# A change to a kernel

A Trainium2 kernel in Tile. Each change is traced through the code before it is run; then its result is given, and at the end why.

## The inputs

From the reference program:

~~~python
D_MODEL = 1024
BATCH = 1
SEQ = 256
DEPTH = 2
DEC_BATCH = 8
DEC_SEQ = 4
PAST_LEN = 2048
PAGE_SIZE = 128
N_MIXERS = 2
N_LRU_LAYERS = (DEPTH + 1) // 2
N_CONF_LAYERS = DEPTH // 2
D_RNN = (D_MODEL * 5) // 4
N_RNN_HEADS = 10
RNN_HEAD_DIM = D_RNN // N_RNN_HEADS
LRU_CONV_W = 4
LRU_C = 8.0
D_CONF = D_MODEL
CONF_CONV_W = 31
N_PEER_HEADS = 8
N_KEYS = 128
N_EXPERTS = N_KEYS * N_KEYS
D_KEY = 256
HALF_KEY = D_KEY // 2
TOPK_HALF = 16
TOPK = 16
PEER_BLOCK = 256
DEEPNORM_ALPHA = (2 * DEPTH) ** 0.25
DEEPNORM_BETA = (8 * DEPTH) ** -0.25
LN_EPS = 1e-5
kernel_name = "hybrid_rglru_conformer_peer_step"
~~~

The reference program's inputs, by name, type and shape:

~~~text
x_prompt: float32 [1, 256, 1024]
x_sample: float32 [8, 4, 1024]
state_lru_h: float32 [1, 8, 1280]
state_lru_conv: float32 [1, 8, 3, 1280]
state_conf_conv: float32 [1, 8, 30, 1024]
c_prompt: float32 [1, 1024]
c_sample: float32 [8, 1024]
w_ada: float32 [2, 1024, 6144]
b_ada: float32 [2, 6144]
ln_mix_g: float32 [2, 1024]
ln_mix_b: float32 [2, 1024]
ln_ffn_g: float32 [2, 1024]
ln_ffn_b: float32 [2, 1024]
lru_w_in: float32 [1, 1024, 2560]
lru_conv_w: float32 [1, 4, 1280]
lru_conv_b: float32 [1, 1280]
lru_w_a: float32 [1, 10, 128, 128]
lru_b_a: float32 [1, 1280]
lru_w_i: float32 [1, 10, 128, 128]
lru_b_i: float32 [1, 1280]
lru_lambda: float32 [1, 1280]
lru_w_out: float32 [1, 1280, 1024]
conf_w_pw1: float32 [1, 1024, 2048]
conf_b_pw1: float32 [1, 2048]
conf_dw_w: float32 [1, 31, 1024]
conf_dw_b: float32 [1, 1024]
conf_ln_g: float32 [1, 1024]
conf_ln_b: float32 [1, 1024]
conf_w_pw2: float32 [1, 1024, 1024]
conf_b_pw2: float32 [1, 1024]
peer_w_q: float32 [2, 1024, 2048]
peer_keys: float32 [2, 8, 2, 128, 128]
peer_u: float32 [2, 16384, 1024]
peer_v: float32 [2, 16384, 1024]
~~~

## The kernel

This version passes the check below. Parts that the changes do not touch are left out, as marked.

~~~python
# ... lines 1 to 5 stand in the diff
F32 = mybir.dt.float32
F32R = mybir.dt.float32r
F16 = mybir.dt.float16
I32 = mybir.dt.int32
U32 = mybir.dt.uint32
AF = mybir.ActivationFunctionType
ALU = mybir.AluOpType
PSUM = bass.MemoryType.PSUM
AX = mybir.AxisListType
# ... lines 15 to 20 stand in the diff
NL = 4
DR = 1280
HR = 10
NE = 16384
ALPHA = float(4 ** 0.25)
# ... lines 26 to 39 left out
RING = 82
# ... lines 41 to 43 left out
WS = 36
WP = 288
WU = WP + NB * WS
# ... lines 47 to 49 left out
LL = 1
IL = (1, 1)
IA = (1, 3, 5, 7)
CC = 1
TS = [[[], []], [[], [(0, 4)]], [[], [(0, 4), (1, 4)]]] + [[[], [(k - 2, 4), (k - 1, 4)]] for k in range(3, 7)] + [[[], [(5, 4), (6, 8)]]]
# ... lines 55 to 61 stand in the diff
FA = [2, 2, 2, 2]
FB = [9,10,8,7]
FD = 1
LA = 4
G4C = 11
# ... lines 67 to 78 left out
VD = 2
FT = (3, 5, 7)
PM = 0
VO = (0, 2, 4, 6, 1, 3, 5, 7)
RH = 3
# ... lines 84 to 91 stand in the diff
CHUNKS = [(0, J1), (J1, J2), (J2, 128)]
def _fm(a):
    a = np.asarray(a)
    c = a.shape[-1]
    a = a.reshape(-1, c // 128, 128)
    return a.transpose(2, 0, 1).reshape(128, -1)
def pack(inp):
    g = {k: np.asarray(v) for k, v in inp.items()}
    cc = np.ascontiguousarray
    out = {}
    tok = np.concatenate([g["x_prompt"].reshape(NP, D), g["x_sample"].reshape(NS, D)], 0)
    out["xT"] = cc(tok.T.reshape(KT, 128, N).transpose(1, 0, 2))
    c = np.concatenate([g["c_prompt"], g["c_sample"]], 0)
    out["cT"] = cc(c.T.reshape(KT, 128, 9).transpose(1, 0, 2))
    out["wada"] = cc(g["w_ada"].reshape(2, 4, 2, 128, 12, 512).transpose(0, 4, 1, 3, 2, 5))
    dwq = np.zeros((32, 8, 4, 32), np.float32)
    dwq[:31] = g["conf_dw_w"][0].reshape(31, 8, 4, 32)
    dwq = dwq.reshape(8, 4, 8, 4, 32).transpose(1, 4, 2, 0, 3)
    parts = {
# ... lines 111 to 117 left out
        "h0": cc(g["state_lru_h"][0].reshape(NB, HR, 128).transpose(2, 1, 0)).reshape(128, -1),
        "conv0": cc(g["state_lru_conv"][0].reshape(NB, 3, HR, 128).transpose(3, 2, 0, 1)).reshape(128, -1),
    }
    out["fv"] = cc(np.concatenate([parts[n] for n, _ in FV_SPEC], 1))
    cv = np.zeros((128, KT, NB, WS), np.float32)
    cv[..., :30] = g["state_conf_conv"][0].reshape(NB, 30, KT, 128).transpose(3, 2, 0, 1)
    out["cconv0"] = cv
    def blocks(w):
# ... lines 126 to 128 left out
    out["w0"] = cc(np.concatenate([blocks(g["lru_w_in"][0]), blocks(g["lru_w_out"][0])], 0))
    out["w1"] = cc(np.concatenate([blocks(g["conf_w_pw1"][0]).reshape(2, 8, 128, 8, 128).transpose(
        1, 0, 2, 3, 4).reshape(16, 128, 8, 128), blocks(g["conf_w_pw2"][0])], 0))
    out["wq"] = cc(np.stack([blocks(g["peer_w_q"][l]) for l in range(2)]))
    out["wg"] = cc(np.stack([g["lru_w_a"][0], g["lru_w_i"][0]]).transpose(2, 1, 0, 3))
    out["keys"] = cc(g["peer_keys"].reshape(2, 16, 128, 128).transpose(0, 3, 1, 2))
    u = g["peer_u"]
# ... lines 136 to 148 stand in the diff
    c16[:, 128:384] = np.repeat(np.arange(128), 2)
    c16[:, 384:640] = np.repeat(np.array(START), 16)
    c16[:, 640:896] = np.repeat(np.array([0] + ROWLEN[:15]), 16)
    c16[:, 896:] = np.repeat(np.arange(16), 16)
    out["c16"] = c16
    return out
OUTS = {"yT": ((128, KT, N), "float32"), "hT": ((128, HR, 9), "float32"), "lcT": ((128, HR, 27), "float32"),
        "ccT": ((128, KT, WU - NP), "float32")}
def unpack(r):
    y = np.asarray(r["yT"]).transpose(2, 1, 0).reshape(N, D)
    h = np.asarray(r["hT"]).transpose(2, 1, 0).reshape(9, DR)
    lc = np.asarray(r["lcT"]).transpose(2, 1, 0).reshape(9, 3, DR)
    w = np.asarray(r["ccT"])
    ws = w[:, :, WP - NP:].reshape(128, KT, NB, WS)[..., 4:34]
    cv = np.concatenate([w[:, :, None, :30], ws], 2).transpose(2, 3, 1, 0).reshape(9, 30, D)
    cc = np.ascontiguousarray
    return (cc(y[:NP]).reshape(1, NP, D), cc(y[NP:]).reshape(NB, NL, D),
            cc(h[:1]).reshape(1, 1, DR), cc(lc[:1]).reshape(1, 1, 3, DR), cc(cv[:1]).reshape(1, 1, 30, D),
            cc(h[1:]).reshape(1, NB, DR), cc(lc[1:]).reshape(1, NB, 3, DR), cc(cv[1:]).reshape(1, NB, 30, D))
# ... lines 168 to 170 left out
def interleave(gens):
    gens = list(gens)
    while gens:
        gens = [g for g in gens if next(g, "end") != "end"]
class Stream:
# ... lines 176 to 181 left out
        self.raw = {}
        self.hl = {}
    def _load(self):
# ... lines 185 to 187 left out
        r = K.sp.tile([128, 1024], F32, name="raw", tag="raw", bufs=RAWB)
        src, idx = self.items[i][:2]
        nc.sync.dma_start(r, src[idx])
        self.raw[i] = r
    def _split(self):
# ... lines 193 to 195 left out
        while self.load_n <= min(i + RAWB - 1, len(self.items) - 1):
            self._load()
        r = self.raw.pop(i)
# ... lines 199 to 201 left out
        h = K.sp.tile([128, 8, 128], F32R, name="wh", tag="wh", bufs=3)
        lo = K.sp.tile([128, 8, 128], F32R, name="wl", tag="wl", bufs=3)
        hf, lf = h.rearrange("p a b -> p (a b)"), lo.rearrange("p a b -> p (a b)")
        nc.scalar.copy(hf, r)
        nc.vector.tensor_sub(lf, r, hf.bitcast(F32))
        self.hl[i] = (h, lo)
    def ahead(self, n):
        while self.split_n < min(self.use_n + n, len(self.items)):
            self._split()
    def next(self, src, idx, look=2):
        i = self.use_n
        self.use_n += 1
        assert self.items[i][0] is src and self.items[i][1] == idx, (i, self.items[i][1], idx)
        while self.split_n <= min(i + look, len(self.items) - 1):
            self._split()
        return self.hl.pop(i)
def peer_order():
    order = [("u", j) for j in range(RING)]
    u, v = RING, 0
    while v < 128:
# ... lines 222 to 227 left out
class Kern:
    def __init__(self, tc, A, dbg=None):
        self.tc, self.nc, self.A, self.dbg = tc, tc.nc, A, dbg or {}
    def build(self, stop=None):
        tc, nc, A = self.tc, self.nc, self.A
        with ExitStack() as ctx:
            self.cp = ctx.enter_context(tc.tile_pool(name="cp", bufs=1))
            self.sp = ctx.enter_context(tc.tile_pool(name="sp", bufs=1))
            self.ps = ctx.enter_context(tc.tile_pool(name="ps", bufs=1, space=PSUM))
            self.dp = ctx.enter_context(tc.tile_pool(name="dp", bufs=1, space=bass.MemoryType.DRAM))
            ctx.enter_context(tc.manual_schedule())
            self.setup()
            for l in range(2):
                self.l = l
                with tc.tile_pool(name=f"mx{l}", bufs=1) as self.bp:
                    self.g4b = (6, G4C)[l]
                    self.qb = 1
                    self.fvt = self.bp.tile([128, NFV - NFL], F32, name="fvt")
                    if l:
                        nc.gpsimd.dma_start(self.fvt, A["fv"][:, NFL:])
                    else:
                        nc.sync.dma_start(self.fvt[:, :30], A["fv"][:, NFL:NFL + 30])
                    if l == 0:
# ... lines 251 to 255 left out
                        nc.sync.dma_start(self.fvt[:, 30:], A["fv"][:, NFL + 30:])
                    if l == 0:
                        self.lru()
                    else:
                        self.conf()
                    if stop == ("mix", l):
# ... lines 262 to 268 stand in the diff
                if stop == ("peer", l):
                    nc.sync.dma_start(A["yT"], self.x)
                    break
    def fv(self, name, i=None, n=1):
        o, c = FVO[name]
        t, o = (self.fvl, o) if o < NFL else (self.fvt, o - NFL)
        if i is None:
            return t[:, o:o + c]
# ... lines 277 to 287 stand in the diff
        self.c16 = cp.tile([128, 1152], F16, name="c16")
        self.ident16 = self.c16[:, :128]
        self.iota2 = self.c16[:, 128:384].rearrange("p (n t) -> p n t", t=2)
        self.thr = self.c16[:, 384:640].rearrange("p (a r) -> p a r", r=16)
        self.dst = self.c16[:, 640:896].rearrange("p (a r) -> p a r", r=16)
        self.io16 = self.c16[:, 896:1152].rearrange("p (a r) -> p a r", r=16)
        nc.gpsimd.dma_start(self.x, A["xT"])
        self.epst = cp.tile([128, 16], F32, name="eps")
        nc.vector.memset(self.epst[:, 0:1], EPS)
        nc.vector.memset(self.epst[:, 1:2], EPS / ALPHA ** 2)
        self.mod = [cp.tile([128, 48, 9], F32, name=f"mod{l}") for l in range(2)]
        self.aH = cp.tile([128, KT, N], F32R, name="aH")
        self.aL = cp.tile([128, KT, N], F32R, name="aL")
        items = [(A["w0"], i, i not in SPLIT0 and i < 20) for i in range(30)]
        for l in range(2):
            if l == 1:
                items += [(A["w1"], i, False) for i in range(24)]
            items += [(A["wq"][l], i, False) for i in range(16)]
            self_ut, self_vt = A["ut"][l], A["vt"][l]
# ... lines 307 to 311 left out
    def wnext(self, look=2):
        src, idx = self.items[self.si][:2]
        self.si += 1
        return self.stream.next(src, idx, look)
    def ada_setup(self):
        nc, A = self.nc, self.A
        cT = self.bp.tile([128, KT, 9], F32, name="cT")
        nc.sync.dma_start(cT, A["cT"])
        self.cS = self.cp.tile([128, KT, 32], F32, name="cS")
# ... lines 321 to 323 left out
        nc.vector.scalar_tensor_tensor(t, t, 1.0, cT, op0=ALU.add, op1=ALU.mult)
        nc.vector.tensor_scalar(self.cS[:, :, :9], t, 0.5, None, op0=ALU.mult)
    def ada(self, parts, look, eng=None, pre=()):
        nc, A = self.nc, self.A
# ... lines 328 to 336 left out
        tiles = []
        def load(i):
            l, b, _, _, _, kp, g, _, _ = jobs[i]
            if i < len(pre):
                w = pre[i]
            else:
                w = self.bp.tile([128, 2, 512], F32, name="adaw", tag="g4k", bufs=self.g4b)
            eng.dma_start(w, A["wada"][l, 4 * b + g, kp])
# ... lines 345 to 350 left out
        for i, (l, b, k0, k1, q, kp, g, st, sp) in enumerate(jobs):
            if st and q == 0:
                pt = self.ps.tile([128, 512], F32, name="adap", tag="g", bufs=2)
            if i + look < len(jobs):
                load(i + look)
            w = tiles.pop(0)
            for kk in range(2):
                nc.tensor.matmul(pt[32 * q:32 * q + 32], self.cS[:, 2 * kp + kk, :], w[:, kk],
                                 start=st and kk == 0, stop=sp and kk == 1,
                                 skip_group_check=True)
            if sp and q == 3:
                if l:
                    yield 0
                sb = self.bp.tile([128, 512], F32, name="adas", tag="g4k", bufs=self.g4b)
                nc.scalar.copy(sb, pt)
# ... lines 366 to 371 left out
    def ada_end(self, l, b, k0, sb, half=False):
        nc, ps = self.nc, self.ps
# ... lines 374 to 383 left out
        for j0, j1 in ((8, 16), (32, 40)):
# ... lines 385 to 393 left out
    def modulate(self, l, hm):
# ... lines 395 to 397 left out
        for k0 in range(0, KT, 2):
# ... lines 399 to 403 left out
            nc.vector.tensor_mul(ts, self.x[:, k0:k0 + 2, NP:].rearrange("p k (b l) -> p k b l", l=NL),
                                 m[:, sc + k0:sc + k0 + 2, 1:9][:, :, :, None].to_broadcast([128, 2, NB, NL]))
            nc.vector.tensor_add(ts, ts,
                                 m[:, sh + k0:sh + k0 + 2, 1:9][:, :, :, None].to_broadcast([128, 2, NB, NL]))
    def mm3(self, pt, w, k_list, ah, al, n0, n1, first, last):
        nc = self.nc
        h, lo = w
        for i, (kb, ka) in enumerate(k_list):
            f = first and i == 0
            e = last and i == len(k_list) - 1
            nc.tensor.matmul(pt, h[:, kb], ah[:, ka, n0:n1], start=f, stop=False)
            nc.tensor.matmul(pt, h[:, kb], al[:, ka, n0:n1], start=False, stop=False)
            nc.tensor.matmul(pt, lo[:, kb], ah[:, ka, n0:n1], start=False, stop=e)
    def proj(self, act=None, tag="mm"):
        pt = self.ps.tile([128, N], F32, name="prj", tag=tag, bufs=2 if tag == "mm" else 4)
# ... lines 419 to 422 left out
        else:
            self.mm3(pt, w, [(k, k) for k in range(KT)], self.aH, self.aL, 0, N, True, True)
        return pt
    def proj3(self, ll=0):
        ws = [self.wnext() for _ in range(3)]
        pts = [self.ps.tile([128, N], F32, name="prj3", tag="acc", bufs=4) for _ in range(3)]
        mm = self.nc.tensor.matmul
        for kk in range(KT + max(LAGS) + ll):
            for (h, lo), pt, k in zip(ws, pts, [kk - g for g in LAGS]):
                if 0 <= k < KT:
                    mm(pt, h[:, k], self.aH[:, k], start=k == 0, stop=False)
                    mm(pt, lo[:, k], self.aH[:, k], start=False, stop=False)
                if 0 <= k - ll < KT:
                    mm(pt, h[:, k - ll], self.aL[:, k - ll], start=False, stop=k - ll == KT - 1)
        return pts
    def ln_begin(self):
        self.zsum = self.bp.tile([128, N], F32, name="zsum", tag="q", bufs=self.qb)
        return self.ps.tile([128, N], F32, name="mean", tag="mm", bufs=2)
# ... lines 441 to 447 left out
    def ln_norm(self, mean, z, zc, fill=None):
        nc, ps = self.nc, self.ps
        v = nc.vector
        nc.scalar.preload_act_table_set("natural_log_exp_and_others")
        var = ps.tile([128, N], F32, name="var", tag="mm", bufs=2)
        if fill:
            fill(FA[self.nln])
        for k0, k1 in ((0, 2), (2, 4), (4, 6), (6, 8)):
            v.tensor_sub(zc[:, k0:k1], z[:, k0:k1], mean[:, None, :].to_broadcast([128, k1 - k0, N]))
# ... lines 457 to 459 left out
        for k in list(range(VD)) + list(range(VD, KT, 2)):
            nc.tensor.matmul(var, self.ones, z[:, k], start=k == 0, stop=k == KT - 2)
        self.stream.ahead(3)
        s = self.bp.tile([128, 3, N], F32, name="lns", tag="g4k", bufs=self.g4b)
        nc.scalar.activation(s[:, 0], var, AF.Ln, bias=self.epst[:, 0:1] if self.eps == EPS else self.epst[:, 1:2])
        nc.scalar.activation(s[:, 1], s[:, 0], AF.Exp, scale=-0.5)
        v.scalar_tensor_tensor(s[:, 0], var, self.eps, s[:, 1], op0=ALU.add, op1=ALU.mult)
# ... lines 467 to 471 left out
        for k0, k1 in ((0, 1), (1, 2), (2, 4), (4, 6), (6, 8)):
            v.scalar_tensor_tensor(zc[:, k0:k1], zc[:, k0:k1], -0.5,
                                   s[:, 1][:, None, :].to_broadcast([128, k1 - k0, N]), op0=ALU.mult, op1=ALU.mult)
            yield k0, k1
    def ln_mod_cols(self, gname, bname, gi, l, which):
        nc, v = self.nc, self.nc.vector
        sh, sc = (0, 8) if which == 0 else (24, 32)
        m = self.mod[l]
        GB = self.cp.tile([128, 2, KT, 9], F32, name="GB", tag="GB")
        gb = self.cp.tile([128, 2, KT], F32, name="gbx", tag="gbx")
        g, b = self.fv(gname, gi, 8), self.fv(bname, gi, 8)
        v.tensor_mul(GB[:, 0], m[:, sc:sc + 8], g[:, :, None].to_broadcast([128, KT, 9]))
        v.tensor_mul(GB[:, 1], m[:, sc:sc + 8], b[:, :, None].to_broadcast([128, KT, 9]))
        v.tensor_add(GB[:, 1], GB[:, 1], m[:, sh:sh + 8])
        v.tensor_scalar(gb[:, 0], g, ALPHA, None, op0=ALU.mult)
        v.tensor_scalar(gb[:, 1], b, ALPHA, None, op0=ALU.mult)
        return GB, gb
    def ln_mod(self, mean, z, zc, cols, which, fill=None, fz=99):
        nc, v = self.nc, self.nc.vector
# ... lines 491 to 496 stand in the diff
            if GB is None:
                fill(fz)
                GB, gb = cols()
            n = k1 - k0
            ts = z[:, k0:k1, NP:]
            tsv = ts.rearrange("p k (b l) -> p k b l", l=NL)
            bc = lambda i: GB[:, i, k0:k1, 1:9][:, :, :, None].to_broadcast([128, n, NB, NL])
            v.tensor_mul(tsv, zc[:, k0:k1, NP:].rearrange("p k (b l) -> p k b l", l=NL), bc(0))
            v.tensor_add(tsv, tsv, bc(1))
            for k in range(k0, k1):
                if k not in ZO:
                    nc.scalar.activation(self.aH[:, k, :NP], zc[:, k, :NP], AF.Identity, scale=GB[:, 0, k, 0:1],
                                         bias=GB[:, 1, k, 0:1])
                if k in ZV:
                    v.tensor_scalar(z[:, k, :NP], zc[:, k, :NP], GB[:, 0, k, 0:1], GB[:, 1, k, 0:1],
                                    op0=ALU.mult, op1=ALU.add)
# ... lines 513 to 515 left out
            if k0 in ZO:
                nc.scalar.copy(self.aH[:, k0:k1], z[:, k0:k1])
            else:
                nc.scalar.copy(self.aH[:, k0:k1, NP:], ts)
# ... lines 520 to 526 left out
                continue
            if prev:
                low(*prev)
            prev = k0, k1
        if prev:
# ... lines 532 to 543 stand in the diff
        nc.vector.tensor_mul(zs.rearrange("p k (b l) -> p k b l", l=NL),
                             ps_s.rearrange("p k (b l) -> p k b l", l=NL),
                             self.mod[l][:, gate + m:gate + m + n, 1:9][:, :, :, None].to_broadcast([128, n, NB, NL]))
        nc.vector.tensor_add(zs, zs, self.x[:, m:m + n, NP:])
    def res_ln(self, z, ps_list_fn, l, gate):
        mean = self.ln_begin()
        for m in range(KT):
# ... lines 551 to 553 left out
            self.residual_p(z, m, pt[:, :NP], l, gate)
            self.residual_s(z, m, 1, pt[:, None, NP:], l, gate)
        self.ln_add(mean, z, KT - 1)
        return mean
    def lru_pre(self):
        nc, A, ps, bp = self.nc, self.A, self.ps, self.bp
        fv = self.fv
        XW = 3 + NP
        XB = bp.tile([128, HR, XW + NB * 7], F32, name="XB", tag="t1")
# ... lines 563 to 569 left out
        nc.vector.tensor_scalar(Q[:, 3], Q[:, 2], 1.0, None, op0=ALU.add)
        nc.vector.reciprocal(Q[:, 3], Q[:, 3])
        nc.vector.tensor_scalar(Q[:, 2], Q[:, 2], -1.0, 1.0, op0=ALU.mult, op1=ALU.add)
# ... lines 573 to 575 left out
        nc.vector.tensor_scalar(Q[:, 3], Q[:, 2], 2.0, None, op0=ALU.add)
# ... lines 577 to 580 left out
        for d in (17, 15, 13, 11, 9, 7, 5, 3, 1):
            nc.vector.tensor_mul(Q[:, 4], Q[:, 4], Q[:, 3])
            nc.vector.tensor_scalar(Q[:, 4], Q[:, 4], 1.0 / d, None, op0=ALU.add)
        nc.vector.tensor_mul(Q[:, 4], Q[:, 4], Q[:, 2])
        nc.vector.scalar_tensor_tensor(Q[:, 5], Q[:, 4], 2.0, Q[:, 0], op0=ALU.mult, op1=ALU.add)
# ... lines 586 to 594 left out
    def lru(self):
        nc, A, ps, bp = self.nc, self.A, self.ps, self.bp
# ... lines 597 to 600 left out
        XC = bp.tile([128, HR, N], F32, name="XC", tag="t2")
        hm = bp.tile([128, KT, N], F32, name="hm", tag="hm")
        self.modulate(0, hm)
        v.tensor_copy(xbs[:, :, :, 0:3], fv("conv0").rearrange("p (h b t) -> p h b t", h=HR, t=3))
        GG = bp.tile([128, HR, N], F32, name="GG", tag="t3")
        yH = bp.tile([128, HR, N], F32R, name="yH")
        wg = bp.tile([128, HR, 2, 128], F32, name="wg", tag="wg")
        while self.stream.load_n < RAWB:
            self.stream._load()
        for h in range(0, HR, 5):
            nc.sync.dma_start(wg[:, h:h + 5], A["wg"][:, h:h + 5])
        T = [bp.tile([128, HR, N], F32, name=f"T{i}", tag=f"T{i}") for i in range(3)]
        tr, ti, te = T
        gen = self.ada([(0, b, i, i + 2) for b in (1, 2) for i in (0, 2)], 4)
        cw = lambda t, h: fv("cw", t * HR + h)
        vs = lambda a: a[:, :, NP:].rearrange("p h (b l) -> p h b l", l=NL)
        def conv(h, pt):
            o = XC[:, h, :NP]
            os = XC[:, h, NP:].rearrange("p (b l) -> p b l", l=NL)
            nc.scalar.activation(XC[:, h], pt, AF.Identity, scale=cw(3, h), bias=fv("cb", h))
            yield
            for t in range(3):
                v.scalar_tensor_tensor(o, XB[:, h, t:t + NP], cw(t, h), o, op0=ALU.mult, op1=ALU.add)
                v.scalar_tensor_tensor(os, xbs[:, h, :, t:t + NL], cw(t, h), os, op0=ALU.mult, op1=ALU.add)
                yield
        late = []
        def flush_late():
            while late:
# ... lines 629 to 770 left out
    def conf(self):
        nc, A, ps, bp = self.nc, self.A, self.ps, self.bp
# ... lines 773 to 786 left out
        def spread(k):
# ... lines 788 to 792 left out
            R = bp.tile([128, 4, WU - 3], F32, name="R", tag="R", bufs=CL)
# ... lines 794 to 797 left out
        def conv(k):
            wt, R = rd.pop(k)
            pd = ps.tile([128, N], F32, name="pd", tag="acc", bufs=4)
            for q in range(8):
# ... lines 802 to 804 left out
                for g in range(4):
                    smp = bass.AP(tensor=R.tensor, offset=R[:, g, WP + 4 * q:].offset, ap=[R.ap[0], [WS, NB], [1, NL]])
# ... lines 807 to 829 left out
        pre = self.proj3()
# ... lines 831 to 862 left out
        hg = bp.tile([128, 2, KT], F32, name="hg")
# ... lines 864 to 892 left out
        pre = self.proj3(LL)
# ... lines 894 to 910 left out
        for i, (S, V, I) in enumerate(jobs):
            v.max(V[:, 0:8], S)
        for i, (S, V, I) in enumerate(jobs):
            v.max_index(I[:, 0:8], V[:, 0:8], S)
        for i, (S, V, I) in enumerate(jobs):
            v.match_replace(W[:, i], V[:, 0:8], S, NEG)
        for i, (S, V, I) in enumerate(jobs):
            v.max(V[:, 8:16], W[:, i])
        for i, (S, V, I) in enumerate(jobs):
# ... lines 920 to 926 left out
    def merge(self, V, I, nh):
        nc, wp = self.nc, self.bp
        v = nc.vector
        cand = wp.tile([128, nh, 50], F32, name="cand", tag="cand")
        W = wp.tile([128, 2, 50], F32, name="candw", tag="candw")
        T = wp.tile([128, nh, 16], F32, name="ts", tag="ts")
        P = wp.tile([128, nh, 16], U32, name="tp", tag="tpx")
        v1, v2 = V[:, :, 0], V[:, :, 1]
        for a0, a1 in ((0, 1), (1, 2), (2, 3), (3, 4), (4, 5), (5, 8), (8, 16)):
            n, w = a1 - a0, ROWLEN[a0]
            o = cand[:, :, START[a0]:START[a0] + n * w]
            if n > 1 and w > 1:
                v.tensor_add(o.rearrange("p h (a b) -> p h a b", b=w),
                             v1[:, :, a0:a1][:, :, :, None].to_broadcast([128, nh, n, w]),
                             v2[:, :, 0:w][:, :, None, :].to_broadcast([128, nh, n, w]))
            elif w > 1:
                v.tensor_add(o, v1[:, :, a0:a1].to_broadcast([128, nh, w]), v2[:, :, 0:w])
            else:
                v.tensor_add(o, v1[:, :, a0:a1], v2[:, :, 0:1].to_broadcast([128, nh, n]))
        yield 900
        for h in range(0, nh, 2):
            self.topk([(cand[:, i], T[:, i], P[:, i]) for i in (h, h + 1)], W)
            yield 1250
        ix = wp.tile([128, 6, nh, 16], F16, name="ix", tag="ix")
# ... lines 951 to 958 left out
        ge = self.bp.tile(sh, F16, name="ge", tag="g4k", bufs=self.g4b)
        t = self.bp.tile(sh, F16, name="gt", tag="g4k", bufs=self.g4b)
        t2 = self.bp.tile(sh, F16, name="gt2", tag="g4k", bufs=self.g4b)
        mb = m16[:, :, None, :].to_broadcast(sh)
        v.tensor_tensor(ge, mb, self.thr[:, None].to_broadcast(sh), op=ALU.is_ge)
        v.tensor_mul(t, ge, self.dst[:, None].to_broadcast(sh))
        yield 2300
        v.tensor_mul(t2, ge, di1[:, :, :, None].to_broadcast(sh))
# ... lines 967 to 970 left out
        i1s, i2s = wp.tile([128, 2, nh, 16], F16, name="isel", tag="isel", bufs=2), None
        self.tree(t2, nh, i1s[:, 0])
        v.tensor_tensor(ge, rs[:, :, None, :].to_broadcast(sh), self.io16[:, None].to_broadcast(sh),
                        op=ALU.is_equal)
        yield 2500
        v.tensor_mul(t, ge, i2f[:, :, :, None].to_broadcast(sh))
        self.tree(t, nh, i1s[:, 1])
        yield 3300
        g = wp.tile([128, nh, 16], F32, name="gsel", tag="gsel", bufs=2)
        q = wp.tile([128, nh, 16], F32, name="gq", tag="gq")
        r = wp.tile([128, 2, nh], F32, name="gr", tag="gr")
        v.tensor_sub(g, T, T[:, :, 0:1].to_broadcast([128, nh, 16]))
        nc.scalar.activation(g, g, AF.Tanh, scale=-0.5)
        yield 200
        v.tensor_scalar(q, g, 1.0, None, op0=ALU.add)
        v.reciprocal(q, q)
        v.tensor_scalar(g, g, -1.0, 1.0, op0=ALU.mult, op1=ALU.add)
        v.tensor_mul(g, g, q)
        v.tensor_reduce(r[:, 0], g, axis=AX.X, op=ALU.add)
        v.reciprocal(r[:, 1], r[:, 0])
        v.tensor_mul(g, g, r[:, 1][:, :, None].to_broadcast([128, nh, 16]))
        self.sel_out = (i1s, g)
        yield 1300
    def pump(self):
        self.pn += 1
        if self.bg2 is not None and (self.pn % 8 < BG2 if self.bg else self.pn * BG3[self.l] % 32 < BG3[self.l]):
            c = next(self.bg2, "end")
            if c == "end":
                self.bg2 = None
            else:
                self.td += c * SLOW
        while self.bg and self.td < self.tp:
# ... lines 1003 to 1007 left out
            except StopIteration:
                self.bg.pop(0)
        self.td = max(self.td, self.tp - 500)
        self.tp = max(self.tp, self.td - 3000)
    def flush(self, gen):
        while gen in self.bg:
            try:
                self.td += next(self.bg[0]) or 0
            except StopIteration:
                self.bg.pop(0)
    def peer(self, l):
        nc, A, ps, bp, wp = self.nc, self.A, self.ps, self.bp, self.bp
        v = nc.vector
        self.tp = self.td = 0.0
        self.bg = []
        self.bg2 = None
        self.pn = 0
# ... lines 1025 to 1031 stand in the diff
        nc.gpsimd.dma_start(self.xs, self.x)
        oA = self.cp.tile([128, 3, 6, 128, 2], F16, name="oA", tag="x")
        TK = [(wp.tile([128, 8, 2, 16], F32, name=f"tv{i}", tag=f"tv{i}"),
               wp.tile([128, 8, 2, 16], U32, name=f"ti{i}", tag=f"ti{i}")) for i in range(2)]
        TKs = (wp.tile([128, 2, 2, 16], F32, name="tvs", tag="tvs"),
               wp.tile([128, 2, 2, 16], U32, name="tis", tag="tis"))
        pss = ps.tile([128, 2, 2, 128], F32, name="pss", tag="g", bufs=2)
        done = {"u": 0}
        def tk_head(S, h):
            W = wp.tile([128, 2, 128], F32, name="tkw", tag="tkw", bufs=1)
# ... lines 1042 to 1044 left out
        def scores(*pair):
            h = pair[0][0] // 2
            sc = ps.tile([128, 2, 2, 128], F32, name="scp", tag="g", bufs=2)
            for m, q in pair:
                for i in range(2):
                    nc.tensor.matmul(sc[:, i, m % 2], q[:, 128 * i:128 * i + 128], keys[m // 8][:, m % 8],
                                     start=True, stop=True, skip_group_check=True)
            hg = h // 2
            for m, q in pair:
                nc.tensor.matmul(pss[32 * hg:32 * hg + 32, h % 2, m % 2], q[:, NP:], keys[m // 8][:, m % 8],
                                 start=True, stop=True, skip_group_check=True)
            S = wp.tile([128, 2, 2, 128], F32, name="S", tag="S", bufs=2)
            nc.scalar.copy(S, sc)
# ... lines 1058 to 1060 left out
        pre = self.proj3()
        if self.fg:
            run_all(self.fg)
        for m in range(16):
            pt = pre.pop(0) if pre else self.proj()
            q = wp.tile([128, N], F32, name="q", tag="q", bufs=self.qb)
            nc.scalar.copy(q, pt)
# ... lines 1068 to 1074 left out
        def tk_sample():
            Ss = wp.tile([128, 2, 2, 128], F32, name="S", tag="S", bufs=2)
            nc.scalar.copy(Ss, pss)
            W = wp.tile([128, 2, 128], F32, name="tkw", tag="tkw", bufs=1)
# ... lines 1079 to 1081 left out
        iT = wp.tile([128, 4, NP], F16, name="iT", tag="iT")
        def fin(i):
            yield from self.merge(*TK[i], 8)
            isel, g = self.sel_out
            pt = ps.tile([128, 2, 128], F16, name="trp", tag="g", bufs=2)
            for w in range(2):
                nc.tensor.transpose(pt[:, w], isel[:, w].rearrange("p h r -> p (h r)"), self.ident16)
            nc.scalar.copy(iT[:, 0:2, 128 * i:128 * i + 128], pt)
            pg = ps.tile([128, 128], F32, name="trg", tag="g", bufs=2)
            nc.tensor.transpose(pg, g.rearrange("p h r -> p (h r)"), self.ident)
# ... lines 1092 to 1104 stand in the diff
                i = nA[0] % 3
                nA[0] += 1
                a = oA[:, i, :g]
                b0 = wp.tile([128, g, cw, 2], F16, name="oB0", tag="oB0")
                bb = wp.tile([128, 2, g, cw, 2], F16, name="oBs" if i else "oB", tag="S" if i else "oB",
                             bufs=2 if i else 1)
                tv = iT[:, :, t0:t0 + n].rearrange("p w (g t) -> p w g t", t=2)
                bc = lambda w, m: tv[:, w][:, :, None, :].to_broadcast([128, g, m, 2])
                v.tensor_tensor(b0, self.iota2[:, j0:j1][:, None].to_broadcast([128, g, cw, 2]), bc(1, cw),
                                op=ALU.is_equal)
                v.tensor_tensor(a, self.iota2[:, None].to_broadcast([128, g, 128, 2]), bc(0, 128),
# ... lines 1116 to 1118 left out
                ab.append((t0, n, a, bb[:, 0], bb[:, 1]))
                return n * 71 + 3 * n * cw * 0.53 + 300
            todo = list(blocks)
            yield build(*todo.pop(0))
            while ab:
# ... lines 1124 to 1129 stand in the diff
                    pg = ps.tile([128, T, cw], F32, name="pgt", tag="mm" if c == 2 and i else "g", bufs=2)
                    pgs.append(pg)
                    for t in range(n):
                        s, e = t // 2, t % 2
                        nc.tensor.matmul(pg[:, t], a[:, s, :, e], bh[:, s, :, e],
                                         start=True, stop=False, skip_group_check=True)
# ... lines 1136 to 1143 stand in the diff
                            sv = store[:, q0 % RING:q0 % RING + q1 - q0, g0:g0 + n]
                            v.scalar_tensor_tensor(sv, pg[:, :n, q0 - j0:q1 - j0].rearrange("p t j -> p j t"),
                                                   1.0 / 4096.0, sv, op0=ALU.mult, op1=ALU.mult)
                yield 640 * len(burst)
# ... lines 1148 to 1153 stand in the diff
        gw = {}
        def wsplit(j):
# ... lines 1156 to 1176 stand in the diff
            nc.tensor.matmul(o, vh[:, d], wl, start=False, stop=False, skip_group_check=True)
            nc.tensor.matmul(o, vl[:, d], wh, start=False, stop=e, skip_group_check=True)
        for kind, j in peer_order():
            if kind == "v":
                if l == 0 and j in ADJ:
                    next(self.fg)
                for c, (j0, j1) in enumerate(CHUNKS):
                    if j == j0:
                        self.flush(G[c])
                wsplit(j)
                wsplit(j + 1)
            if j >= 126 and kind == "v":
                continue
            w = self.wnext()
# ... lines 1191 to 1200 stand in the diff
                else:
                    done["u"] = j
# ... lines 1203 to 1209 stand in the diff
                gw.pop(j)
                self.td += 1135
            self.tp += 2620
            self.pump()
        while self.bg:
            self.flush(self.bg[0])
        if self.bg2 is not None:
            run_all(self.bg2)
        ws = [self.wnext(1), self.wnext(1)]
# ... lines 1219 to 1226 stand in the diff
        yield from self.merge(*TKs, 2)
        isel, g = self.sel_out
        ef = wp.tile([128, 2, 32], F32, name="ef", tag="ef")
        ei = wp.tile([128, 2, 32], I32, name="ei", tag="ei")
        for w in range(2):
            v.scalar_tensor_tensor(ef[:, w], isel[:, w].rearrange("p h r -> p (h r)"), 128.0,
# ... lines 1233 to 1256 stand in the diff
            gather(A["ur"], 0, c)
        for c in range(32):
            if c + AH < 32:
                gather(A["ur"], 0, c + AH)
            r = rows.pop((0, c))
            v.scalar_tensor_tensor(r, r, 1.0, hft, op0=ALU.mult, op1=ALU.mult, accum_out=act[:, c:c + 1])
            yield 1200
        for c in range(AH):
            gather(vrows, 1, c)
        nc.scalar.activation(act, act, AF.Gelu)
        v.tensor_mul(act, act, g.rearrange("p h r -> p (h r)"))
        S2 = self.bp.tile([128, 32, 32], F32, name="S2", tag="g4k", bufs=self.g4b)
        v.tensor_mul(S2, act[:, :, None].to_broadcast([128, 32, 32]),
                     self.sel[:, None, :].to_broadcast([128, 32, 32]))
        yield 1200
        po = ps.tile([128, 512], F32, name="so", tag="g", bufs=2)
        for c in range(32):
            if c == CP:
                while self.bg:
                    yield 0
                self.sacc = [wp.tile([128, 512], F32, name="sacc", tag="S", bufs=2),
                             self.bp.tile([128, D], F32, name="sacd", tag="g4k", bufs=self.g4b)]
                nc.scalar.copy(self.sacc[0], po)
            if c + AH < 32:
                gather(vrows, 1, c + AH)
            r = rows.pop((1, c))
            if c >= CP:
                d = self.sacc[1]
                if c > CP:
                    v.scalar_tensor_tensor(d, r, act[:, c:c + 1], d, op0=ALU.mult, op1=ALU.add)
# ... lines 1287 to 1290 left out
            for i in range(2):
                gq = 64 * (c % 2) + 32 * i
                nc.tensor.matmul(po[gq:gq + 32], S2[:, c], r[:, 512 * i:512 * i + 512],
                                 start=c < 2, stop=c >= CP - 2, skip_group_check=True)
            self.tp += 600
            yield 0
    def peer_end(self, l):
# ... lines 1298 to 1320 stand in the diff
                nc.tensor.matmul(mean, self.ones, z[:, VO[p - 2]], start=p == 2, stop=False)
            if p > PM + 1:
                v.tensor_add(self.zsum, self.zsum if p > PM + 2 else z[:, VO[PM]], z[:, VO[p - 1]])
        nc.tensor.matmul(mean, self.ones, self.zsum, start=PM == 0, stop=False)
        nc.tensor.matmul(mean, self.ones, z[:, VO[-1]], start=False, stop=True)
# ... lines 1326 to 1328 left out
        for k0, k1 in self.ln_norm(mean, z, zc):
            for k in range(k0, k1):
                g, b = self.fv("lnf_g", 8 + k), self.fv("lnf_b", 8 + k)
                if k in FT:
                    nc.vector.tensor_scalar(self.x[:, k], zc[:, k], g, b, op0=ALU.mult, op1=ALU.add)
                else:
                    nc.scalar.activation(self.x[:, k], zc[:, k], AF.Identity, scale=g, bias=b)
            nc.sync.dma_start(self.A["yT"][:, k0:k1], self.x[:, k0:k1])
_IN_NAMES = ["xT", "cT", "wada", "fv", "cconv0", "w0", "w1", "wq", "wg", "keys", "ut", "ur", "vt", "c32", "c16"]
def kernel(**inputs):
    import concourse.bacc as _bacc
    from concourse.bass_utils import run_bass_kernel_spmd as _run
    arrays = pack(inputs)
    for k in ("ut", "vt", "w0", "w1", "wq"):
        arrays[k] = arrays[k].reshape(arrays[k].shape[:-2] + (1024,)) if k != "vt" else arrays[k]
# ... lines 1344 to 1348 left out
    for name, (shape, dt) in OUTS.items():
        args[name] = nc.dram_tensor(name, shape, mybir.dt.from_np(np.dtype(dt)), kind="ExternalOutput").ap()
# ... lines 1351 to 1354 left out
~~~

## The check

Each version is built for the chip and then run in the instruction-level simulator with its race detector on. The run must end, and the outputs must be finite and agree with the reference within bounds. A version can fail by a data race, a semaphore race, a deadlock, NaN or inf, wrong values, a read of memory that it has not written, or a refusal by the build. The simulator fills memory that was never written with NaN and refuses most reads of bytes that still belong to an earlier tile. Tile gives a tile its slot at its first write; tiles of one tag take their slots in the order in which the code first writes them, while other ready work may be reordered; a deadlock over slots is found when the kernel is built.

## Change 1, to the kernel above

~~~diff
--- before.py
+++ after.py
@@ -1,5 +1,6 @@
 import numpy as np
 from contextlib import ExitStack
+from itertools import chain
 import concourse.bass as bass
 import concourse.tile as tile
 from concourse import mybir
@@ -15,6 +16,8 @@
 D = 1024
 KT = 8
 NP = 256
+ND = 240
+XP = NP - ND
 NS = 32
 N = NP + NS
 NB = 8
@@ -55,7 +58,7 @@
 ZO = (0, 1, 2, 3, 4, 5, 6, 7)
 ZV = (1, 3, 5, 7)
 ZL = ()
-ADJ = tuple(range(52, 88, 4)) + (96, 98, 100, 102)
+ADJ = (52, 56, 60, 66, 70, 74, 78, 82, 92, 96, 98, 102, 104)
 DQ = [2,2,2,2,2,2,2,0]
 FC = [0,0,0,0,0,0,0,0]
 FE = 1
@@ -84,8 +87,8 @@
 XA = [4, 0, 4, 0, 1] * 2
 GA = [4, 0, 4, 0, 1] * 2
 SLOW = 1.18
-BG2 = 4
-BG3 = (20, 24)
+BG2 = 6
+BG3 = (30, 32)
 CPS = (8, 4)
 J1 = 46
 J2 = 88
@@ -136,13 +139,14 @@
     out["ut"] = cc(u.reshape(2, 128, 128, 8, 128).transpose(0, 2, 4, 3, 1))
     out["ur"] = cc(u.reshape(2 * NE, D))
     out["vt"] = cc(g["peer_v"].reshape(2, 128, 128, D).transpose(0, 2, 1, 3))
-    c32 = np.zeros((128, 352), np.float32)
+    c32 = np.zeros((128, 368), np.float32)
     c32[:, :128] = np.eye(128)
     c32[:, 128:256] = 1.0 / D
     pp = np.arange(128)[:, None]
     c32[:, 256:288] = pp % 32 == np.arange(32)[None]
     for i in range(2):
         c32[:, 288 + 32 * i:320 + 32 * i] = (pp % 32 == np.arange(32)[None]) & (pp // 32 % 2 == i)
+    c32[:, 352:] = pp % XP == np.arange(XP)[None]
     out["c32"] = c32
     c16 = np.zeros((128, 128 + 256 + 768), np.float16)
     c16[:, :128] = np.eye(128)
@@ -262,7 +266,7 @@
                         nc.sync.dma_start(A["yT"], self.x)
                         return
                 with tc.tile_pool(name=f"pr{l}", bufs=1) as self.bp:
-                    self.g4b = 4
+                    self.g4b = 5
                     self.qb = 3
                     self.peer(l)
                     self.peer_end(l)
@@ -277,11 +281,12 @@
         return t[:, o + i:o + i + n]
     def setup(self):
         nc, A, cp = self.nc, self.A, self.cp
-        self.c32 = cp.tile([128, 352], F32, name="c32")
+        self.c32 = cp.tile([128, 368], F32, name="c32")
         nc.sync.dma_start(self.c32, A["c32"])
         self.ident = self.c32[:, :128]
         self.ones = self.c32[:, 128:256]
         self.sel = self.c32[:, 256:288]
+        self.selx = self.c32[:, 352:]
         self.fvl = cp.tile([128, NFL], F32, name="fvl")
         nc.sync.dma_start(self.fvl, A["fv"][:, :NFL])
         self.x = cp.tile([128, KT, N], F32, name="x", tag="x")
@@ -491,6 +496,7 @@
         GB, gb = cols if isinstance(cols, tuple) else (None, None)
         if which:
             self.hfs = self.cp.tile([128, KT, NS], F32, name="hfs", tag="hfs")
+            self.hfx = self.cp.tile([128, KT, 32], F32, name="hfx", tag="hfx")
         low = lambda k0, k1: v.tensor_sub(self.aL[:, k0:k1], z[:, k0:k1], self.aH[:, k0:k1].bitcast(F32))
         prev = None
         for k0, k1 in self.ln_norm(mean, z, zc, fill):
@@ -532,12 +538,14 @@
             low(*prev)
         if which:
             nc.scalar.copy(self.hfs, z[:, :, NP:])
+            nc.scalar.copy(self.hfx.rearrange("p k (i t) -> p k i t", t=XP),
+                           z[:, :, ND:NP][:, :, None, :].to_broadcast([128, KT, 32 // XP, XP]))
         for k in range(KT):
             nc.scalar.activation(self.x[:, k], zc[:, k], AF.Identity, scale=gb[:, 0, k:k + 1],
                                  bias=gb[:, 1, k:k + 1])
-    def residual_p(self, z, m, ps_p, l, gate):
-        self.nc.vector.scalar_tensor_tensor(z[:, m, :NP], ps_p, self.mod[l][:, gate + m, 0:1],
-                                            self.x[:, m, :NP], op0=ALU.mult, op1=ALU.add)
+    def residual_p(self, z, m, ps_p, l, gate, n=NP):
+        self.nc.vector.scalar_tensor_tensor(z[:, m, :n], ps_p, self.mod[l][:, gate + m, 0:1],
+                                            self.x[:, m, :n], op0=ALU.mult, op1=ALU.add)
     def residual_s(self, z, m, n, ps_s, l, gate):
         nc = self.nc
         zs = z[:, m:m + n, NP:]
@@ -1025,7 +1033,7 @@
         self.xs = self.dp.tile([128, KT, N], F32, name="xs", tag="xs")
         nA = [0]
         aH, aL = self.aH, self.aL
-        store = bp.tile([128, RING, NP], F32, name="store", tag="store")
+        store = bp.tile([128, RING, ND], F32, name="store", tag="store")
         keys = [self.bp.tile([128, 8, 128], F32, name=f"keys{i}", tag="g4k", bufs=self.g4b) for i in range(2)]
         for i in range(2):
             nc.gpsimd.dma_start(keys[i], A["keys"][l, :, 8 * i:8 * i + 8])
@@ -1092,13 +1100,22 @@
             nc.scalar.mul(iT[:, 2, 128 * i:128 * i + 128], pg, 4096.0)
             v.scalar_tensor_tensor(iT[:, 3, 128 * i:128 * i + 128], pg, 4096.0,
                                    iT[:, 2, 128 * i:128 * i + 128], op0=ALU.mult, op1=ALU.subtract)
+            if i:
+                pk = wp.tile([128, 3, 128], F32, name="pk", tag="cand")
+                row = lambda w: isel[96:, w].rearrange("p h r -> p (h r)")
+                for w in range(2):
+                    v.scalar_tensor_tensor(pk[96:, w], row(w), 128.0, row(1 - w), op0=ALU.mult, op1=ALU.add)
+                nc.scalar.copy(pk[96:, 2], g[96:].rearrange("p h r -> p (h r)"))
+                self.xin = wp.tile([128, 3, 16], F32, name="xin", tag="xin")
+                for h in range(8):
+                    nc.gpsimd.dma_start(self.xin[XP * h:XP * h + XP], pk[128 - XP:, :, 16 * h:16 * h + 16])
             yield 200
         self.bg += [tk_sample(), fin(0), fin(1)]
         def gphase(c):
             j0, j1 = CHUNKS[c]
             cw = j1 - j0
             T = (512 // cw) // 2 * 2
-            blocks = [(t0, min(T, NP - t0)) for t0 in range(0, NP, T)]
+            blocks = [(t0, min(T, ND - t0)) for t0 in range(0, ND, T)]
             ab = []
             def build(t0, n):
                 g = n // 2
@@ -1124,6 +1141,8 @@
                 for _ in range(2):
                     if todo:
                         yield build(*todo.pop(0))
+                while done["u"] < j1:
+                    yield None
                 burst, ab[:] = ab[:2], ab[2:]
                 pgs = []
                 for i, (t0, n, a, bh, bl) in enumerate(burst):
@@ -1136,8 +1155,6 @@
                         nc.tensor.matmul(pg[:, t], a[:, s, :, e], bl[:, s, :, e],
                                          start=False, stop=True, skip_group_check=True)
                     self.tp += 52 * n + 50
-                while done["u"] < j1:
-                    yield None
                 for pg, (g0, n, _, _, _) in zip(pgs, burst):
                     for q0, q1 in ((j0, min(j1, RING)), (max(j0, RING), j1)):
                         if q0 < q1:
@@ -1148,6 +1165,7 @@
         G = [gphase(c) for c in range(len(CHUNKS))]
         self.bg += [G[0]]
         smp = self.sample(l, TKs)
+        xtra = self.extra(l)
         self.bg += [G[1], G[2]]
         ut, vt = [], []
         acc = None
@@ -1156,21 +1174,21 @@
             c = [i for i, (j0, j1) in enumerate(CHUNKS) if j0 <= j < j1]
             if j in gw or not c or G[c[0]] in self.bg:
                 return
-            wh = wp.tile([128, NP], F32R, name="gh", tag="gh", bufs=3)
-            wl = wp.tile([128, NP], F32R, name="gl", tag="gl", bufs=3)
+            wh = wp.tile([128, ND], F32R, name="gh", tag="gh", bufs=3)
+            wl = wp.tile([128, ND], F32R, name="gl", tag="gl", bufs=3)
             self.split_act(wh, wl, store[:, j % RING])
             self.td += 350
             gw[j] = (wh, wl)
         self.store = store
         flat = store.rearrange("p a b -> p (a b)")
         if l == 0:
-            pre = [flat[:, NP * j:NP * (j + 4)].rearrange("p (k c) -> p k c", k=2)
-                   for j in list(range(46, 82, 4)) + [0, 4, 8]]
+            pre = [flat[:, o:o + 1024].rearrange("p (k c) -> p k c", k=2)
+                   for o in [J1 * ND + 1024 * i for i in range(8)] + [1024 * i for i in range(4)]]
             self.fg = self.ada([(1, 0, P0, 4), (1, 1, 0, P0 - 1)], 12, None, pre)
         def vmm(j, w, d):
             wh, wl = gw[j]
             vh, vl = w
-            o = acc[d // 2][:, d % 2]
+            o = acc[d // 2][:, d % 2, :ND]
             f = j == 0 and d % 2 == 0
             e = j == 127 and d % 2 == 1
             nc.tensor.matmul(o, vh[:, d], wh, start=f, stop=False, skip_group_check=True)
@@ -1191,10 +1209,10 @@
             if kind == "u":
                 if j % 2 == 0:
                     pu = ps.tile([128, 2, NP], F32, name="pu", tag="mm", bufs=2)
-                self.mm3(pu[:, j % 2], w, [(k, k) for k in range(KT)], aH, aL, 0, NP, True, True)
+                self.mm3(pu[:, j % 2, :ND], w, [(k, k) for k in range(KT)], aH, aL, 0, ND, True, True)
                 if j % 2:
                     s = j % RING - 1
-                    nc.scalar.activation(store[:, s:s + 2], pu, AF.Gelu)
+                    nc.scalar.activation(store[:, s:s + 2], pu[:, :, :ND], AF.Gelu)
                 done["u"] = j + (j % 2)
                 if j % 2:
                     done["u"] = j + 1
@@ -1203,7 +1221,7 @@
                 self.td += 1135
             else:
                 if acc is None:
-                    self.bg2 = smp
+                    self.bg2 = chain(xtra, smp)
                     acc = [ps.tile([128, 2, NP], F32, name=f"acc{i}", tag="acc", bufs=4) for i in range(4)]
                 for d in range(KT):
                     vmm(j, w, d)
@@ -1219,8 +1237,64 @@
         def last(d):
             for j in (126, 127):
                 vmm(j, ws[j - 126], d)
-            return acc[d // 2][:, d % 2]
+            return acc[d // 2][:, d % 2, :ND]
         self.vlast = last
+    def gatherer(self, ei, rows):
+        def gather(tab, w, c):
+            r = self.bp.tile([128, D], F32, name="grow", tag="g4k", bufs=self.g4b)
+            self.nc.gpsimd.indirect_dma_start(out=r, out_offset=None, in_=tab,
+                                              in_offset=bass.IndirectOffsetOnAxis(ap=ei[:, w, c:c + 1], axis=0))
+            rows[w, c] = r
+        return gather
+    def rows_in(self, src):
+        nc, ps = self.nc, self.ps
+        hft = self.bp.tile([128, D], F32, name="hft", tag="g4k", bufs=self.g4b)
+        for b in range(2):
+            pt = ps.tile([128, 4, 128], F32, name="hfp", tag="g", bufs=2)
+            for k in range(4):
+                for hg in range(4):
+                    nc.tensor.matmul(pt[32 * hg:32 * hg + 32, k], src[:, 4 * b + k], self.ident,
+                                     start=True, stop=True, skip_group_check=True)
+            nc.scalar.copy(hft[:, 512 * b:512 * b + 512], pt.rearrange("p a b -> p (a b)"))
+        return hft
+    def extra(self, l):
+        nc, A, wp = self.nc, self.A, self.bp
+        v = nc.vector
+        xin = self.xin
+        ei = wp.tile([128, 2, 16], I32, name="xi", tag="xi")
+        v.tensor_scalar(ei, xin[:, 0:2], float(l * NE), None, op0=ALU.add)
+        yield 100
+        hft = self.rows_in(self.hfx)
+        act = wp.tile([128, 16], F32, name="xact", tag="xact")
+        v.memset(act, 0.0)
+        rows = {}
+        gather = self.gatherer(ei, rows)
+        vrows = A["vt"].rearrange("l j i d -> (l j i) d")
+        AH = 2
+        for c in range(AH):
+            gather(A["ur"], 0, c)
+        yield 0
+        for c in range(16):
+            if c + AH < 16:
+                gather(A["ur"], 0, c + AH)
+            r = rows.pop((0, c))
+            v.scalar_tensor_tensor(r, r, 1.0, hft, op0=ALU.mult, op1=ALU.mult, accum_out=act[:, c:c + 1])
+            yield 1200
+        for c in range(AH):
+            gather(vrows, 1, c)
+        nc.scalar.activation(act, act, AF.Gelu)
+        v.tensor_mul(act, act, xin[:, 2])
+        yield 0
+        d = self.saccx = self.bp.tile([128, D], F32, name="saccx", tag="g4k", bufs=self.g4b)
+        for c in range(16):
+            if c + AH < 16:
+                gather(vrows, 1, c + AH)
+            r = rows.pop((1, c))
+            if c:
+                v.scalar_tensor_tensor(d, r, act[:, c:c + 1], d, op0=ALU.mult, op1=ALU.add)
+            else:
+                v.tensor_scalar(d, r, act[:, c:c + 1], None, op0=ALU.mult)
+            yield 1200
     def sample(self, l, TKs):
         nc, A, ps, wp = self.nc, self.A, self.ps, self.bp
         v = nc.vector
@@ -1233,24 +1307,13 @@
                                    isel[:, 1 - w].rearrange("p h r -> p (h r)"), op0=ALU.mult, op1=ALU.add)
             v.tensor_scalar(ei[:, w], ef[:, w], float(l * NE), None, op0=ALU.add)
         yield 400
-        hft = self.bp.tile([128, D], F32, name="hft", tag="g4k", bufs=self.g4b)
-        for b in range(2):
-            pt = ps.tile([128, 4, 128], F32, name="hfp", tag="g", bufs=2)
-            for k in range(4):
-                for hg in range(4):
-                    nc.tensor.matmul(pt[32 * hg:32 * hg + 32, k], self.hfs[:, 4 * b + k], self.ident,
-                                     start=True, stop=True, skip_group_check=True)
-            nc.scalar.copy(hft[:, 512 * b:512 * b + 512], pt.rearrange("p a b -> p (a b)"))
-            yield 0
+        hft = self.rows_in(self.hfs)
+        yield 0
         act = wp.tile([128, 32], F32, name="sact", tag="sact")
         v.memset(act, 0.0)
         rows = {}
         CP = CPS[l]
-        def gather(tab, w, c):
-            r = self.bp.tile([128, D], F32, name="grow", tag="g4k", bufs=self.g4b)
-            nc.gpsimd.indirect_dma_start(out=r, out_offset=None, in_=tab,
-                                         in_offset=bass.IndirectOffsetOnAxis(ap=ei[:, w, c:c + 1], axis=0))
-            rows[w, c] = r
+        gather = self.gatherer(ei, rows)
         vrows = A["vt"].rearrange("l j i d -> (l j i) d")
         AH = 2
         for c in range(AH):
@@ -1298,23 +1361,30 @@
         nc, ps, bp = self.nc, self.ps, self.bp
         self.x = self.cp.tile([128, KT, N], F32, name="x", tag="x")
         nc.gpsimd.dma_start(self.x, self.xs)
-        flat = self.store.rearrange("p a b -> p (a b)")[:, NP * 28:NP * 28 + 2 * KT * N]
+        flat = self.store.rearrange("p a b -> p (a b)")[:, 6400:6400 + 2 * KT * N]
         zz = flat.rearrange("p (t k n) -> p t k n", t=2, k=KT)
         fill = (lambda n: self.fill(self.fg, n)) if l == 0 else None
         z, zc = zz[:, 0], zz[:, 1]
-        pf = ps.tile([128, KT, NS], F32, name="pf", tag="g", bufs=2)
+        pf = ps.tile([128, KT, XP + NS], F32, name="pf", tag="g", bufs=2)
         for k in range(KT):
-            nc.tensor.matmul(pf[:, k], self.sacc[0][:, 128 * (k % 4):128 * (k % 4) + 128],
+            nc.tensor.matmul(pf[:, k, :XP], self.saccx[:, 128 * k:128 * k + 128], self.selx, start=True, stop=True,
+                             skip_group_check=True)
+            nc.tensor.matmul(pf[:, k, XP:], self.sacc[0][:, 128 * (k % 4):128 * (k % 4) + 128],
                              self.c32[:, 288 + 32 * (k // 4):320 + 32 * (k // 4)], start=True, stop=False,
                              skip_group_check=True)
-            nc.tensor.matmul(pf[:, k], self.sacc[1][:, 128 * k:128 * k + 128], self.sel, start=False, stop=True,
+            nc.tensor.matmul(pf[:, k, XP:], self.sacc[1][:, 128 * k:128 * k + 128], self.sel, start=False, stop=True,
                              skip_group_check=True)
         v = nc.vector
-        self.residual_s(z, 0, KT, pf, l, 40)
+        gate = self.mod[l][:, 40:48]
+        v.tensor_mul(z[:, :, ND:NP], pf[:, :, :XP], gate[:, :, 0:1].to_broadcast([128, KT, XP]))
+        v.tensor_mul(z[:, :, NP:].rearrange("p k (b l) -> p k b l", l=NL),
+                     pf[:, :, XP:].rearrange("p k (b l) -> p k b l", l=NL),
+                     gate[:, :, 1:9][:, :, :, None].to_broadcast([128, KT, NB, NL]))
+        v.tensor_add(z[:, :, ND:], z[:, :, ND:], self.x[:, :, ND:])
         mean = self.ln_begin()
         for p, m in enumerate(VO):
             o = self.vlast(m)
-            self.residual_p(z, m, o, l, 40)
+            self.residual_p(z, m, o, l, 40, ND)
             if p == 6 and fill:
                 fill(FV)
             if 2 <= p <= PM + 1:
~~~

### Trace

1. Hunks in order.
 - `chain` import. `ND = 240`, `XP = 16`. New `ADJ` (13 entries, as before), `BG2`, `BG3`.
 - `c32` is 368 wide, and `selx` is columns 352 to 368.
 - `g4b` goes from 4 to 5 in the peer pool.
 - `hfx` [128,8,32] is added in `cp`. `residual_p` gains `n`.
 - `store` is [128,82,240].
 - `fin(1)` writes `pk` (tag "cand") and moves it by eight DMAs into `xin`.
 - `gphase` covers 240 tokens, and the wait on `done["u"]` moves above the matmuls.
 - `gh`/`gl`, `vmm`, `pu` and `last` become 240 wide. `pre` offsets change.
 - `extra` is new and is chained ahead of `sample`. `gatherer` and `rows_in` are factored out.
 - `peer_end` moves `z` to 6400 and makes `pf` [128,8,48].

2. Layout of the extra tokens. In `fin(1)`, partitions 112 to 127 are tokens 240 to 255. `pk[96:, w]` is written for w = 0, 1 and `pk[96:, 2]` by the scalar copy. All start at partition 96, and both vector inputs start there too, so they share a quadrant. The DMA reads `pk[128 - XP:, :, 16 * h:16 * h + 16]`, shape [16,3,16], into `xin[16h:16h+16]`. Heads 0, 3 and 7 give partitions 0–15, 48–63 and 112–127, so all 128 partitions are written. `pk[:96]` stays unwritten and nobody reads it. Partition p is therefore head p//16, token p%16.

3. Does the row of hidden state match? `hfx` holds columns i*16+t, two copies of 16 tokens. `rows_in` writes `pt[32 * hg:32 * hg + 32, k]` by identity matmul, so partition p carries token p%16. `selx` is `pp % XP == np.arange(XP)`, summing the eight heads of a token. The source `z[:, :, ND:NP]` is the modulated prompt: `ZO` lists every k, and `nc.scalar.copy(self.aH[:, k0:k1], z[:, k0:k1])` takes all of z as the modulated activation. The three layouts agree.

4. Indices and weights. `row(0)*128+row(1)` is i1*128+i2 for `ur`, and the swap fits `vt`, packed with `transpose(0, 2, 1, 3)`. Adding `l * NE` keeps values below 32768, exact in fp32. `xin[:, 2]` is the normalised g, used as `sample` uses it. `saccx` is first written at c = 0 by `tensor_scalar`, then accumulated for c = 1 to 15.

5. Is `xin` set before `extra` reads it? The generator is lazy, and `bg2 = chain(xtra, smp)` is set at the first v matmul. By then `self.flush(G[c])` for j = 0 has run `bg[0]` until G[0] left, so `tk_sample`, `fin(0)` and `fin(1)` came first. `next(self.bg2, "end")` accepts a chain object.

6. `pre` against live store rows, taking one load per `ADJ` entry (the loader's lines are left out; twelve loads plus one further step fit the thirteen entries).
 - pre[0] covers 11040 to 12064, rows 46–50; at v = 52 rows up to 51 are split.
 - pre[3] ends at 15136, row 63; entry 66.
 - pre[7] ends at 19232, row 80; entry 82. The store ends at 19680.
 - pre[8] is rows 0–4, u 82–86; entry 92.
 - pre[9] reaches row 8, u 90; entry 96.
 - pre[10] reaches row 12, u 94; entry 98.
 - pre[11] ends at 4096, row 17, u 99; entry 102.
 Later u writes only reach slots 0 to 45, and those are u 82 to 127, written before they are split. The new `ADJ` fits the new pitch.

7. `z`/`zc` occupy 6400 to 6400 + 4608 = 11008. That lies between 4096 and 11040, clear of every `pre` tile. Its rows 26–45 are u 108–127, and `wsplit(126)` and `wsplit(127)` run before the final matmuls, which read `gw` and not `store`.

8. PSUM partials. `acc[d // 2][:, d % 2, :ND]` keeps d = 0 and 1 in one 2 KiB bank. `f` starts only on even d; per the Trainium skill a start clears the bits of the whole bank, so d odd overwrites first and then adds. Columns 240–255 are unwritten, but `last` returns `:ND` and `residual_p(..., 40, ND)` reads 240. `pu[:, :, :ND]` is likewise confined. `pf` takes 8*48*4 = 1536 bytes; each `start=True` for `:XP` comes before that k's two-step sample group, and the previous k's group is closed. No partial sum is lost.

9. z coverage: `residual_p` writes 0–239, the two `tensor_mul` write 240–255 and 256–287, and the add takes `self.x[:, :, ND:]`. Each multiply has one PSUM input. No hole remains.

10. Could slots of "g4k" run out? In `extra` the peak is `hft` plus three rows, 4 of 5. Then `saccx` persists. `sample` peaks at `hft` plus three rows, or `S2` plus three rows, giving 5 of 5. At c = CP, `S2` has had its last reader, so `sacd` takes its place. `peer_end` reads `saccx` and `sacd` in `pf` before `lns`. It fits exactly.

11. Could PSUM "g" (2 slots) lock? The moved wait means no `pg` is held across `yield None`, so `hfp` can rotate. Builds held during the wait occupy "oB" and the two "S" slots; the next "S" writer, `sacc`, waits with `while self.bg`. A burst of G[1] takes both "g" slots if `po` is not open yet. Before v = 46 about 92 pumps at 6/8 give about 69 steps. `extra` has 35 yields and `sample` about 45 before `po`, roughly 80. For c = 2 the second `pg` is in "mm", and all u are then done, so one "g" suffices beside `po`. The margin is moderate, but it holds.

12. "cand": `pk` is 1536 bytes against `cand` 8*50*4 = 1600, and `sample`'s `cand` waits for the eight DMAs. No cycle, since those DMAs need only `pk`.

13. Space in the peer pool: store −5248, g4k +4096, gh/gl −384, small tiles +384, a total of −1152. `cp` grows 1024 + 64 = 1088. The peer phase nets −64. The mixer phases grow 1088, and their totals cannot be formed from the printed lines.

14. Weighing: shapes, indices, overlaps and ordering close. The riskiest new access is `pre` written over live store rows, closed by `ADJ` as in step 6; the "g" and g4k slots and mixer space are residual risks. The forecast is that the version passes.

Verdict before the run: it passes the check (chance of passing: 79 in 100).

### Result

The version passed the check.

## Why change 1 passed

A near version deadlocked:

~~~text
DeadlockException: Deadlock detected!
Tile raw_6094 (needed by I-6095, InstDMACopy from kernel.py::194) is waiting for a slot of tag 'raw' (without tag= or offset=, a tile's tag is its name) of pool 'sp' (bufs=4); all of that tag's slots are held by raw_5852, raw_5891, raw_5981, raw_6058.
Tile hfp_6012 (needed by I-6013, InstMatmult from kernel.py::1256) is waiting for a slot of tag 'g' of pool 'ps' (bufs=2); all of that tag's slots are held by pgt_5927, pgt_5952.
If the tiles on a line above must be live at the same time, raise bufs= for their tag or give some of them another tag.
  line 1421, in kernel: with tile.TileContext(nc) as tc:
~~~

From that version to this one:

~~~diff
--- before.py
+++ after.py
@@ -1142,4 +1142,6 @@
                     if todo:
                         yield build(*todo.pop(0))
+                while done["u"] < j1:
+                    yield None
                 burst, ab[:] = ab[:2], ab[2:]
                 pgs = []
@@ -1154,6 +1156,4 @@
                                          start=False, stop=True, skip_group_check=True)
                     self.tp += 52 * n + 50
-                while done["u"] < j1:
-                    yield None
                 for pg, (g0, n, _, _, _) in zip(pgs, burst):
                     for q0, q1 in ((j0, min(j1, RING)), (max(j0, RING), j1)):
~~~

The weak place is tag "g", which has two slots. Both `gphase` (`pgt`) and the new `rows_in` (`hfp`) use it, and `rows_in` runs from `bg2`, which `pump` advances between u steps.

In the near version a burst wrote its `pg` tiles and then stopped at `while done["u"] < j1: yield None`. Their only reader, the `scalar_tensor_tensor` into `sv`, came after that wait. The message shows the result: `hfp_6012`, needed by matmult `I-6013`, wants "g" while `pgt_5927` and `pgt_5952` hold both slots. The holder is likely `G[1]`: `G[0]` is flushed before `bg2` is set, and `G[2]` puts its second `pg` in "mm". The cycle, likely: the scaling needs store rows from later u matmuls, and these stand behind the waiting `hfp` matmul. The stuck `raw_6094` load is likely the same stall further back.

Now the wait stands before `burst, ab[:] = ab[:2], ab[2:]`. No `yield` separates the `pg` matmuls from their reader, and the u steps they need were issued earlier. The deciding rule, a slot freed only after its readers, agrees with the message and the check's text. A build deadlock gives no program, so nothing reaches a chip.

The trace in hindsight. Step 11 decided it: "no `pg` is held across `yield None`, so `hfp` can rotate" is exactly the difference from the near version.

One false count, harmless: step 6, "at v = 52 rows up to 51 are split". The v = 51 trip already runs `wsplit(j + 1)`, so row 52 is split too.

Step 11's 92 pumps rest on `peer_order`, and step 6's load-to-`ADJ` pairing on the loader; both are partly left out. Steps 10 and 11 also pass over `adap` (tag "g") and `adas` (tag "g4k"), which `self.fg` allocates in layer 0; where it yields is partly left out. The pass settles these doubts, and the mixer space of step 13, for the build and simulator only.

To carry over. When a new generator allocates from a slot tag that another generator uses, check that the other does not suspend between writing its tiles and issuing their last reader when those tiles hold all of the tag's slots and that reader needs work queued behind the new allocation.
